# A change to a kernel

A Trainium2 kernel in raw Bass. Each change is traced through the code before it is run; then its result is given, and at the end why.

## The inputs

From the reference program:

~~~python
D_MODEL = 1024
BATCH = 1
SEQ = 256
DEPTH = 2
DEC_BATCH = 1
DEC_SEQ = 256
PAST_LEN = 128
N_EVEN = (DEPTH + 1) // 2
N_ODD = DEPTH // 2
ALPHA = (2.0 * DEPTH) ** 0.25
BETA = (8.0 * DEPTH) ** -0.25
LN_EPS = 1e-5
D_FF = 2816
CONV_W = 4
CONV_PAD_LEFT = 2
ML_WIDTH = D_MODEL
ML_HEADS = 4
ML_DH = ML_WIDTH // ML_HEADS
ML_QKV_BLOCK = 4
ML_NBLK = ML_WIDTH // ML_QKV_BLOCK
ML_CHUNK = 128
LRU_WIDTH = D_MODEL
LRU_BLOCKS = 16
LRU_BDIM = LRU_WIDTH // LRU_BLOCKS
LRU_C = 8.0
HG_HEADS = 8
HG_DH = 128
HG_WIDTH = HG_HEADS * HG_DH
HG_CHUNK = 16
RET_HEADS = 4
RET_DK = 256
RET_DV = 256
RET_QK_WIDTH = RET_HEADS * RET_DK
RET_WIDTH = RET_HEADS * RET_DV
RET_CHUNK = 128
ROPE_BASE = 10000.0
EVEN_SIZES = [ML_WIDTH, ML_WIDTH, LRU_WIDTH, LRU_WIDTH]
ODD_SIZES = [HG_WIDTH] * 5 + [RET_QK_WIDTH, RET_QK_WIDTH, RET_WIDTH, RET_WIDTH]
EVEN_IN = sum(EVEN_SIZES)
ODD_IN = sum(ODD_SIZES)
kernel_name = 'hybrid_bidir_mlstm_rglru_hgrn2_retnet_encoder'
~~~

The reference program's inputs, by name, type and shape:

~~~text
x_prompt: float32 [1, 256, 1024]
x_sample: float32 [1, 256, 1024]
ffn_a_w_in: float32 [2, 1024, 5632]
ffn_a_w_out: float32 [2, 2816, 1024]
ffn_b_w_in: float32 [2, 1024, 5632]
ffn_b_w_out: float32 [2, 2816, 1024]
ln_g: float32 [2, 3, 1024]
ln_b: float32 [2, 3, 1024]
ev_w_in: float32 [1, 1024, 4096]
ev_w_out: float32 [1, 2048, 1024]
ml_conv_w: float32 [1, 4, 1024]
ml_conv_b: float32 [1, 1024]
ml_wq: float32 [1, 256, 4, 4]
ml_wk: float32 [1, 256, 4, 4]
ml_wv: float32 [1, 256, 4, 4]
ml_w_ig: float32 [1, 2, 3072, 4]
ml_b_ig: float32 [1, 2, 4]
ml_w_fg: float32 [1, 2, 3072, 4]
ml_b_fg: float32 [1, 2, 4]
ml_norm_g: float32 [1, 1024]
lru_conv_w: float32 [1, 4, 1024]
lru_conv_b: float32 [1, 1024]
lru_w_a: float32 [1, 2, 16, 64, 64]
lru_b_a: float32 [1, 2, 1024]
lru_w_x: float32 [1, 2, 16, 64, 64]
lru_b_x: float32 [1, 2, 1024]
lru_lambda: float32 [1, 2, 1024]
od_w_in: float32 [1, 1024, 9216]
od_w_out: float32 [1, 2048, 1024]
hg_lb_logits: float32 [2, 1024]
hg_norm_g: float32 [1, 1024]
ret_norm_g: float32 [1, 1024]
~~~

## The kernel

This version passes the check below. Parts that the changes do not touch are left out, as marked.

~~~python
from contextlib import ExitStack
import concourse.bass as bass
import numpy as np
from concourse import mybir
F32 = mybir.dt.float32
F32R = mybir.dt.float32r
U8 = mybir.dt.uint8
ALU = mybir.AluOpType
ACT = mybir.ActivationFunctionType
P = 128
SEQS, L = 2, 256
T = SEQS * L
# ... lines 13 to 15 left out
KD = D // P
# ... lines 17 to 23 left out
EV_SLOTS, OD_SLOTS = 5 * KD, 10 * KD
NH = 4
HT = 2
HG = 8
LEVELS = 7
CW = 32
# ... lines 30 to 36 left out
ROWS = 3 * 32 + NH
# ... lines 38 to 49 left out
def build(nc, a):
    off = [(nc.sbuf_base + 63) // 64 * 64]
    def at(name, shape, dt, where):
        return nc.alloc_sbuf_tensor_at(name, shape, dt, offset=where)
# ... lines 54 to 58 left out
    def sb(name, shape, dt=F32, area=off):
        t = at("sb_" + name, shape, dt, area[0])
        area[0] += size(shape, dt)
        assert area[0] <= nc.sbuf_usable_end, (name, area[0], nc.sbuf_usable_end)
        return t
    w4 = sb("w4", [P, 3, KD, 4])
# ... lines 65 to 72 left out
    con = sb("con", [P, NC - P])
    mean_r = sb("mean_r", [P, P], F32R)
# ... lines 75 to 81 stand in the diff
    gT = sb("gT", [P, SB, ROWS])
    odd_area = [off[0]]
# ... lines 84 to 91 stand in the diff
    free = (max(odd_area[0], ev_area[0]) + 511) // 512 * 512
    fa = [free]
# ... lines 94 to 97 left out
    lt = at("sb_lt", [P, 4, T], F32, fa[0] - 4 * T * 4)
    wgs = sb("wgs", [P, 3, KD, 4 * NH, 4], F32, fa)
# ... lines 100 to 106 left out
    yhB = sb("yhB", [P, KD, T], F32R, ma)
    ylB = sb("ylB", [P, KD, T], F32R, ma)
    q_all = at("sb_q_all", [P, KD, T], F32, free)
    k_all = at("sb_k_all", [P, KD, T], F32, free + KD * T * 4)
    tmp = ma[0]
    va = [tmp]
    vT = sb("vT", [P, NB, D], F32, va)
    e0 = [ev_area[0] - 4 * T * 4]
# ... lines 115 to 122 stand in the diff
    th = sb("th", [P, 2, 2, T], F32, e1)
    la = sb("la", [P, 2, T], F32, e1)
# ... lines 125 to 132 left out
    gi = sb("gi", [ROWS, L], F32, e2)
    gf = sb("gf", [ROWS, L], F32, e2)
    g1 = sb("g1", [ROWS, L], F32, e2)
    g2 = sb("g2", [ROWS, L], F32, e2)
# ... lines 137 to 145 left out
    gst = at("sb_gst", [P, KD, T], F32, yB + KD * T * 4)
    vst = at("sb_vst", [P, KD, NB, P], F32, yB)
# ... lines 148 to 175 left out
    def vc(name, i, n=1):
        return vec[:, bass.ds(VEC[name][0] + i, n)]
# ... lines 178 to 188 left out
    with ExitStack() as ctx:
        ps = ctx.enter_context(nc.psum_tensor("ps", [P, 8, T], F32))
        def sem(name):
            return ctx.enter_context(nc.semaphore("s_" + name))
        const_in, odd_in, out_done = sem("const_in"), sem("odd_in"), sem("out_done")
        x_in = [[sem(f"x_in{q}_{k}") for k in range(0, KD, 2)] for q in range(SEQS)]
        raw_in, bd_in = [sem("raw_in0"), sem("raw_in1")], sem("bd_in")
        hi_done, lo_done, w_used = sem("hi_done"), sem("lo_done"), sem("w_used")
        prep_d, prep_a = sem("prep_d"), sem("prep_a")
# ... lines 198 to 203 stand in the diff
        x_dve, x_act, xh_done, xl_pool, xl_dve = (sem(n) for n in ("x_dve", "x_act", "xh_done", "xl_pool", "xl_dve"))
        scaled = sem("scaled")
        silu_done, glu_done, h_done = sem("silu_done"), sem("glu_done"), sem("h_done")
        um_zero, u_ev, c_lin, c_done, bd_done = sem("um_zero"), sem("u_ev"), sem("c_lin"), sem("c_done"), sem("bd_done")
        q_mm, q_ev = sem("q_mm"), sem("q_ev")
        rows_mm, grow_ev, f_mm, i_mm, neg_done, marg_mm = (
            sem(n) for n in ("rows_mm", "grow_ev", "f_mm", "i_mm", "neg_done", "marg_mm"))
        vt_mm, vt_ev = sem("vt_mm"), sem("vt_ev")
        rows_a, g_done, marg_done, thr_done, gT_mm, gT_ev = (
# ... lines 213 to 219 stand in the diff
        hvar_mm, hvar_in, hrstd_done = sem("hvar_mm"), sem("hvar_in"), sem("hrstd_done")
        mix_done = sem("mix_done")
        lzero, lu_ev, lx_done, lg_mm, gelu_done, lt_done = (
            sem(n) for n in ("lzero", "lu_ev", "lx_done", "lg_mm", "gelu_done", "lt_done"))
        la_done, lw_done, lsq_done, lix_done = (
            sem(n) for n in ("la_done", "lw_done", "lsq_done", "lix_done"))
        a_sig, a_i, a_q, a_kq, a_g, a_vt_mm, a_vt = (
            sem(n) for n in ("a_sig", "a_i", "a_q", "a_kq", "a_g", "a_vt_mm", "a_vt"))
        a_diag_mm, a_diag, a_cp, a_lv_mm, a_up, a_pred = (
            sem(n) for n in ("a_diag_mm", "a_diag", "a_cp", "a_lv_mm", "a_up", "a_pred"))
        a_off_mm, a_off, a_pv, a_sq, a_var, a_vin, a_rstd = (
            sem(n) for n in ("a_off_mm", "a_off", "a_pv", "a_sq", "a_var", "a_vin", "a_rstd"))
        r_q, r_k, rv_ev, rg_ev, rvt_mm, rvt_ev, rqk_mm, ratt_done, rz_ev, rz_done = (
            sem(n) for n in ("r_q", "r_k", "rv_ev", "rg_ev", "rvt_mm", "rvt_ev", "rqk_mm", "ratt_done", "rz_ev",
                             "rz_done"))
        rsq_done = sem("rsq_done")
        kinds = ["ffn", "even", "ffn", "ffn", "odd", "ffn"]
        own = {"ffn": IN_SLOTS, "even": EV_SLOTS, "odd": OD_SLOTS}
# ... lines 238 to 259 left out
        def gelu_of(t):
            return lgl if t < KD - 1 else lg7
# ... lines 262 to 272 left out
        class Slot:
            def __init__(self, n0, i, per, j):
                self.half, self.par = n0 // 2 + (per // 2) * i + j // 2, j % 2
                self.n = 2 * self.half + self.par
        def part(q):
            return slice(q * L, (q + 1) * L)
# ... lines 279 to 283 left out
        def _(sync):
            def load(src, kt, sl):
                sync.wait_ge(hi_done, sl.n + 1)
                sync.wait_ge(lo_done, sl.n + 1)
# ... lines 288 to 299 left out
            for kind, n0, fi in stages:
# ... lines 301 to 303 left out
                elif kind == "even":
# ... lines 305 to 325 left out
                    stream(a["w_evo"], 0, KD, KD, n0 + EV_SLOTS)
# ... lines 327 to 331 left out
            for q in range(SEQS):
                m = SEQS * (len(stages) - 1) + q
                for k in range(KD):
# ... lines 335 to 340 left out
                    sync.dma_start(a["out"][k, :, part(q)], x[:, k, part(q)]).then_inc(out_done, 16)
            sync.wait_ge(out_done, 16 * KD * SEQS)
        @block.gpsimd
        def _(pool):
            pool.sem_inc(lo_done, 2)
            def lo(kt, sl):
                pool.wait_ge(hi_done, sl.n + 3)
                n = kt * P
                pool.tensor_tensor(wl[:, sl.par, 0:n], raw[:, sl.par, 0:n], wh[:, sl.par, 0:n].bitcast(F32),
                                   ALU.subtract).then_inc(lo_done, 1)
            def los(n, kt, n0, last, begun=False, ln=None):
                if begun:
                    lo(kt, Slot(n0, 0, 2, 2))
                with pool.Fori(int(begun), n // 2 - 1) as i:
                    for j in range(1, 3):
                        lo(kt, Slot(n0, i, 2, j))
                lo(kt, Slot(n0, n // 2 - 1, 2, 1))
                if last:
                    if ln is not None:
                        pool.wait_ge(sq_done, KD * ln + KD - 2)
                    lo(last, Slot(n0, n // 2 - 1, 2, 2))
            def low_of_x(n, q, tiles):
                g = SEQS * n + q
                for k in tiles:
# ... lines 365 to 367 left out
                    pool.tensor_tensor(xl[:, k, part(q)], x[:, k, part(q)], xh[:, k, part(q)].bitcast(F32),
                                       ALU.subtract).then_inc(xl_pool, 1)
            def centre(ln, q=0):
                pool.wait_ge(mean_ev, ln + q + 1)
                pool.wait_ge(sq_done, KD * ln + KD - 1 + q)
                for k in SUB_POOL:
                    pool.tensor_tensor(x[:, k, part(q)], x[:, k, part(q)], lt[:, 1, part(q)],
                                       ALU.subtract).then_inc(sub_pool, 1)
            for q in range(SEQS):
                lo(KD, Slot(0, 0, 2, q))
# ... lines 378 to 384 stand in the diff
                more = st < len(stages) - 1
                if kind == "ffn":
                    los(IN_SLOTS, KD, n0, KH, begun=True)
                    los(OUT_SLOTS, KH, n0 + IN_SLOTS, 0)
                elif kind == "even":
                    for j in range(2, 5):
                        lo(KD, Slot(n0, 0, 2, j))
                    pool.wait_ge(um_zero, 1)
                    for t in range(KD):
                        if t >= 2:
                            pool.wait_ge(vt_mm, t - 1)
                        for j in range(2):
                            pool.tensor_tensor(bd[:, t % 2, j, :].rearrange("p (b d) -> p b d", d=4),
                                               w4[:, j + 1, t, None, :].to_broadcast([P, 32, 4]),
# ... lines 399 to 406 stand in the diff
                        lo(KD, Slot(n0, 0, 2, j))
                    los(KD, KD, n0 + EV_SLOTS, KD if more else 0, ln=st)
# ... lines 409 to 412 left out
                if more:
                    if kind == "ffn":
                        lo(KD, Slot(stages[st + 1][1], 0, 2, 0))
# ... lines 416 to 418 left out
                    lo(KD, Slot(stages[st + 1][1], 0, 2, 1))
# ... lines 420 to 424 left out
        def _(pe):
            pe.sem_inc(w_used, 2)
            def proj_late(bank, kt, sl, rh, rl, between=()):
                pe.wait_ge(hi_done, sl.n + 3)
                out = ps[:, bank, :]
                for k in range(kt):
# ... lines 431 to 433 left out
                    if k in between:
                        between[k]()
                pe.wait_ge(lo_done, sl.n + 3)
# ... lines 437 to 439 left out
            def proj(bank, kt, sl, rh, rl, start=True, stop=True, ks=None):
                first, end = ks or (0, kt)
                if first == 0:
                    pe.wait_ge(hi_done, sl.n + 3)
                    pe.wait_ge(lo_done, sl.n + 3)
# ... lines 445 to 460 left out
            def pair(banks, sls, n, rest=None, after_ffn=True):
# ... lines 462 to 468 left out
                def mul(z, q, w, x_, k, start=False, stop=False):
                    return pe.matmul(out[z][:, part(q)], w[:, sls[z].par, k * P:(k + 1) * P], x_[:, k, part(q)],
# ... lines 471 to 473 left out
                def low(q, k):
# ... lines 475 to 486 left out
                pe.wait_ge(lo_done, first.n + 3)
# ... lines 488 to 507 left out
                pe.wait_ge(lo_done, second.n + 3)
# ... lines 509 to 547 left out
            def out_phase(ln, n0, kt, parts, second_half=None):
# ... lines 549 to 581 left out
                def late_half(kh, between):
# ... lines 583 to 589 left out
                    pe.wait_ge(lo_done, sl.n + 3)
# ... lines 591 to 624 left out
                pe.wait_ge(lo_done, sl.n + 3)
# ... lines 626 to 646 left out
                at = (2, 3) if per == 2 else (0, 1)
# ... lines 648 to 652 left out
            def even(n0, st, rest):
# ... lines 654 to 725 left out
                def early_out(f, bank):
                    def y_b(k):
                        if f == 0 and k in (0, KD - 1):
                            pe.wait_ge(mix_done, KD - (k == 0))
                        return yhB[:, k, :]
# ... lines 731 to 749 left out
                def keys_queries(h):
# ... lines 751 to 755 left out
                                               q_all[:, HT * h + z, q * L:(q + 1) * L],
                                               start=z == 0, stop=z == HT - 1)
# ... lines 758 to 773 stand in the diff
                        for q in range(SEQS):
                            for sb_ in range(SB):
                                o = (HT * h + z) * P
                                mm = pe.matmul(ps[:, 4 + z, q * L:(q + 1) * L], vT[:, q * SB + sb_, o:o + P],
                                               att[:, q, sb_, :], start=sb_ == 0, stop=sb_ == SB - 1)
                    mm.then_inc(pv_mm, 1)
# ... lines 780 to 785 stand in the diff
                neg_max(0, 0)
                for b in range(SB):
                    mm = pe.transpose(ps[:, 5, b * P:b * P + ROWS], gi[:, b * P:(b + 1) * P], ident[0:ROWS, 0:ROWS])
                mm.then_inc(gT_mm, 1)
                neg_max(0, 1)
                for h in range(NH):
# ... lines 792 to 801 left out
                    if h == 0:
                        pe.wait_ge(thr_done, 1)
# ... lines 804 to 811 stand in the diff
                            o = q * L + (P if d == 0 else 0)
                            mm = pe.matmul(ps[:, 2 + d, o:o + P], cn("ones"), E[:, q, L:L + P], start=False, stop=True)
# ... lines 814 to 822 left out
            def odd(n0, st, rest):
# ... lines 824 to 838 left out
                def mix(h):
# ... lines 840 to 858 left out
                    for b_ in range(NB):
                        for y in range(0, P, CW):
                            c = slice(b_ * P + y, b_ * P + y + CW)
                            mm = pe.matmul(ps[y:y + CW, 5, c], ks[:, c], hq[:, c], start=True, stop=True)
                    mm.then_inc(a_diag_mm, 1)
                    def level(l):
                        pe.wait_ge(a_cp, LEVELS * h + l + 1)
                        if l == 0:
                            pe.wait_ge(a_pred, LEVELS * h)
                        elif l == 1:
                            pe.wait_ge(a_diag, h + 1)
                        else:
                            pe.wait_ge(a_pred, LEVELS * h + l - 1)
                        W = max(CW, 1 << l)
                        for b_ in range(NB):
                            for y in range(0, P, W):
                                o = b_ * P
                                t0 = o + (y ^ (1 << l) if 1 << l >= CW else y)
# ... lines 877 to 912 left out
                    pe.wait_ge(a_up, LEVELS * h + LEVELS)
                    pe.wait_ge(a_pred, LEVELS * h + LEVELS - 1)
# ... lines 915 to 922 left out
                    pe.wait_ge(a_pred, LEVELS * h + LEVELS)
# ... lines 924 to 998 left out
            for st, (kind, n0, fi) in enumerate(stages):
# ... lines 1000 to 1009 left out
                else:
                    (even if kind == "even" else odd)(n0, st, rest)
                    mixed += MIX_EVEN if kind == "even" else MIX_ODD
                    y_h, y_l = (yhA, ylA) if kind == "even" else (yhB, ylB)
# ... lines 1014 to 1027 left out
        def _(act):
            def split(kt, sl):
                act.wait_ge(raw_in[sl.par], 16 * (sl.half + 1))
                act.wait_ge(w_used, sl.n + 1)
                act.activation(wh[:, sl.par, 0:kt * P], raw[:, sl.par, 0:kt * P], ACT.Copy).then_inc(hi_done, 1)
            def ln_and_exp():
                act.preload_act_table_set("natural_log_exp_and_others")
            def used(sl):
# ... lines 1036 to 1041 stand in the diff
                act.activation(sp[:, 1, :], lam, ACT.Abs).then_inc(prep_a, 1)
                act.wait_ge(prep_a, 1)
                act.activation(sp[:, 1, :], sp[:, 1, :], ACT.Exp, scale=-1.0).then_inc(prep_a, 1)
# ... lines 1045 to 1047 left out
                act.activation(lb[:, 0:2, :], lb[:, 0:2, :], ACT.Exp).then_inc(prep_a, 1)
            def ffn(fi, n0, nxt, ln):
# ... lines 1050 to 1058 left out
                with act.Fori(1, FT // 2 - 1) as i:
# ... lines 1060 to 1066 left out
            def out_splits(n0, kt, nxt, ln, n=OUT_SLOTS, begun=1):
                for j in range(begun, 5):
                    split(kt, Slot(n0, 0, 2, j))
                    if j == n // KD + 1:
                        act.wait_ge(y_done, YN * ln + 3)
                        act.activation(xh[:, 0, :], x[:, 0, :], ACT.Copy).then_inc(centre_in, 1)
                with act.Fori(2, n // 2 - 1) as i:
# ... lines 1074 to 1078 left out
            def layer_norm(ln, kind):
                ffn_, more = kind == "ffn", ln < len(stages) - 1
                def square(q):
                    act.wait_ge(mean_mm, 3 * ln + 2 + q)
                    act.activation(lt[:, 0, part(q)], ps[:, MEAN_BANK[q], part(q)], ACT.Square).then_inc(msq_done, 1)
                def last(q):
                    act.wait_ge(y_done, YN * ln + KD + 2 + q)
                    act.activation(lt[:, 2, part(q)], x[:, KD - 1, part(q)], ACT.Square).then_inc(sq_done, 1)
                def log(q):
                    act.wait_ge(var_in, SEQS * ln + q + 1)
                    act.activation(lt[:, 3, part(q)], lt[:, 3, part(q)], ACT.Ln).then_inc(rstd_done, 1)
                def rstd(q):
                    m = SEQS * ln + q
                    act.wait_ge(rstd_done, 2 * m + 1)
                    act.activation(ps[:, VAR_BANK[q], part(q)], lt[:, 3, part(q)], ACT.Exp, scale=-0.5).then_inc(rstd_done, 1)
                def tile(q, k):
                    m = SEQS * ln + q
                    x_k, h_k, b = x[:, k, part(q)], xh[:, k, part(q)], vc("ln_b", ln * KD + k)
# ... lines 1097 to 1102 left out
                    elif more:
                        act.wait_ge(x_dve, len(BY_DVE) * m + upto(BY_DVE, k))
                        act.activation(h_k, x_k, ACT.Copy).then_inc(xh_done, 1)
# ... lines 1106 to 1109 left out
                act.activation(lt[:, 1, part(0)], ps[:, MEAN_BANK[0], part(0)], ACT.Copy).then_inc(mean_ev, 1)
# ... lines 1111 to 1126 left out
                if not more:
                    act.wait_ge(var_mm, SEQS * ln + 2)
                    act.activation(lt[:, 1, part(1)], ps[:, MEAN_BANK[1], part(1)], ACT.Copy).then_inc(mean_ev, 1)
                for k in range(KD):
                    tile(1, k)
            def head_rstd(c, r):
# ... lines 1133 to 1136 left out
                act.activation(r, r, ACT.Exp, scale=-0.5).then_inc(hrstd_done, 1)
            def even(n0):
                def sl(j):
                    return Slot(n0, 0, 2, j)
                def query_out(t):
                    act.wait_ge(q_mm, t + 1)
                    act.activation(q_all[:, t, :], ps[:, Q_BANK, :], ACT.Copy, scale=1.0 / 16.0).then_inc(q_ev, 1)
                def value_out(t):
                    act.wait_ge(vt_mm, t + 1)
                    v = vT[:, :, t * P:(t + 1) * P]
                    if t >= KD - 2:
                        act.activation(v, blocks(ps[:, v_bank(t), :]), ACT.Copy).then_inc(vt_ev, 1)
                        return
                    act.activation(v.rearrange("p b (i c) -> p i b c", i=2),
                                   ps[:, 2:0:-1, 0:NB * 64].rearrange("p i (b c) -> p i b c", b=NB),
                                   ACT.Copy).then_inc(vt_ev, 1)
# ... lines 1153 to 1155 left out
                def gelu(t):
# ... lines 1157 to 1159 left out
                    act.activation(gelu_of(t)[:], ps[:, 2 if t < KD - 1 else 1, :], ACT.Gelu_apprx_tanh).then_inc(gelu_done, 1)
                def decay(t, between=None):
                    act.wait_ge(lt_done, 4 * t + 2)
                    for d in range(2):
                        act.activation(la[:, d, :], th[:, 0, d, :], ACT.Exp,
# ... lines 1165 to 1167 left out
                    if between:
                        between()
# ... lines 1170 to 1173 left out
                def lru_in(t):
# ... lines 1175 to 1179 left out
                    act.activation(lum[:, :, 2:2 + L], seqs(ps[:, 1, :]), ACT.Copy).then_inc(lu_ev, 1)
                def gates(t):
                    for g in range(2):
                        if t >= 1:
                            act.wait_ge(sum_out if g else scan_done, t)
                        for d in range(2):
# ... lines 1186 to 1191 stand in the diff
                def inner_in(t):
                    used(sl(ev_m(t)))
# ... lines 1194 to 1198 left out
                    act.activation(um[:, t % 2, :, 2:2 + L], seqs(ps[:, 0, :]), ACT.Copy).then_inc(u_ev, 1)
# ... lines 1200 to 1213 left out
                def row_copies():
                    act.wait_ge(rows_mm, 1)
                    act.activation(grow[:], ps[:, 6, 0:L], ACT.Copy).then_inc(grow_ev, 1)
                    query_out(KD - 1)
                for t in range(1, KD):
# ... lines 1219 to 1229 left out
                    value_out(t - 1)
                    if last:
                        act.preload_act_table(ACT.Silu)
                        gates(t)
                        silu(t)
                        decay(t, row_copies)
# ... lines 1236 to 1241 stand in the diff
                        if t + 1 in early:
                            inner_in(t + 1)
# ... lines 1244 to 1247 left out
                act.activation(g1[:], ps[0:ROWS, 3, 0:L], ACT.Abs, bias=gb[0:ROWS, 1:2]).then_inc(rows_a, 1)
                ln_and_exp()
                act.wait_ge(rows_a, 1)
                act.activation(g1[:], g1[:], ACT.Exp, scale=-1.0).then_inc(rows_a, 1)
                act.wait_ge(rows_a, 2)
                act.activation(g2[:], g1[:], ACT.Ln, bias=1.0).then_inc(rows_a, 1)
# ... lines 1254 to 1261 left out
                act.wait_ge(scan_done, KD)
                gate(1, 0)
                split(KD, sl(28))
                act.wait_ge(gT_mm, 1)
                act.activation(gT[:], ps[:, 5, 0:SB * P].rearrange("p (b r) -> p b r", b=SB)[:, :, 0:ROWS],
# ... lines 1267 to 1273 stand in the diff
                        act.activation(E[:], E[:], ACT.Exp).then_inc(e_done, 1)
                    for n in EV_GAP1[h]:
# ... lines 1276 to 1292 left out
                    act.activation(k_all[:, HT * h:HT * h + HT, :], ps[:, 4:6, :], ACT.Copy).then_inc(hv_done, 1)
                head_rstd(NH - 1, rs[:])
            def odd(n0):
# ... lines 1296 to 1299 left out
                def value(h):
# ... lines 1301 to 1303 left out
                    act.activation(hi_[:], ps[:, 3, :], ACT.Copy).then_inc(a_i, 1)
# ... lines 1305 to 1324 left out
                def root(h):
# ... lines 1326 to 1328 left out
                    act.activation(hrs[:], hrs[:], ACT.Exp, scale=-0.5).then_inc(a_rstd, 1)
                def mix(h):
# ... lines 1331 to 1333 left out
                    act.activation(hvt[:], blocks(ps[:, 3, :]), ACT.Copy).then_inc(a_vt, 1)
                    for l in range(LEVELS):
                        if l == 0:
                            act.wait_ge(a_kq, h + 1)
                        else:
                            act.wait_ge(a_up, LEVELS * h + l)
                        if l >= 2:
                            act.wait_ge(a_lv_mm, LEVELS * h + l - 1)
                        KQ_l = KQ[:, l % 2, :, :]
                        act.activation(halves(KQ_l, 1 << l)[0], halves(Lo[:], 1 << l)[0], ACT.Copy)
                        act.activation(halves(KQ_l, 1 << l)[1], halves(Up[:], 1 << l)[1], ACT.Copy).then_inc(a_cp, 1)
                        if l == 0:
                            ahead(od_slot(h, 0))
                        elif l == 2:
                            ahead(od_slot(h, 1))
                            act.activation(rv[:], ps[:, 4, :], ACT.Copy).then_inc(rv_ev, 1)
# ... lines 1350 to 1353 left out
                        elif l == 4:
                            ahead(od_slot(h, 3))
                            act.activation(gst[:, h, :], ps[:, 3, :], ACT.Copy).then_inc(rg_ev, 1)
                            act.wait_ge(rvt_mm, h + 1)
                            act.activation(vst[:, h, :, :], blocks(ps[:, 4, :]), ACT.Copy).then_inc(rvt_ev, 1)
# ... lines 1359 to 1370 left out
                    act.activation(hat[:, 1, :, :], blocks(ps[:, 5, :]), ACT.Copy).then_inc(a_off, 1)
# ... lines 1372 to 1383 left out
                def ret(r):
# ... lines 1385 to 1393 left out
                    act.activation(rhv[:], o, ACT.Copy).then_inc(hv_done, 1)
# ... lines 1395 to 1403 left out
            for q in range(SEQS):
                for k in range(KD):
                    act.wait_ge(x_in[q][k // 2], 16)
                    act.activation(xh[:, k, part(q)], x[:, k, part(q)], ACT.Copy).then_inc(xh_done, 1)
# ... lines 1408 to 1421 left out
        def _(dve):
            steps = [0]
            def step(ins, n=None):
                steps[0] += 1
                ins.then_inc(step_done, 1)
                dve.wait_ge(step_done, steps[0] + loop[0])
# ... lines 1428 to 1437 left out
            def constants():
# ... lines 1439 to 1443 left out
                dve.tensor_tensor(lb[:, 1, :], l1, lb[:, 2, :], ALU.subtract).then_inc(prep_d, 1)
# ... lines 1445 to 1464 left out
            def ffn(fi, n0):
                n_ = FT // 2
                with dve.Fori(0, n_) as i, passes(i, n_, 2):
                    for b in range(2):
# ... lines 1469 to 1476 left out
                        dve.tensor_tensor(hl[:, bass.ds(j, 1), :].rearrange("p a t -> p (a t)"), hf[:, b, :],
                                          hh_j.bitcast(F32), ALU.subtract).then_inc(h_done, 1)
# ... lines 1479 to 1526 left out
            def layer_norm(ln, kind, slots):
                ffn_, more = kind == "ffn", ln < len(stages) - 1
                own_, zero = KD - len(SUB_POOL), ps[:, VAR_BANK[0], part(1)]
                def last(q):
# ... lines 1531 to 1535 left out
                    dve.tensor_tensor(x7, x7, ps[:, 5 - q, part(q)], ALU.add).then_inc(y_done, 1)
                def variance(q):
# ... lines 1538 to 1540 left out
                    dve.scalar_tensor_tensor(lt[:, 3, part(q)], ps[:, VAR_BANK[q], part(q)], EPS, lt[:, 0, part(q)],
                                             ALU.add, ALU.subtract).then_inc(var_in, 1)
                def sub(q, k):
                    x_k = x[:, k, part(q)]
                    dve.tensor_tensor(x_k, x_k, ps[:, MEAN_BANK[q], part(q)], ALU.subtract).then_inc(sub_done, 1)
# ... lines 1546 to 1557 left out
                def low(q, k):
# ... lines 1559 to 1578 left out
                low(0, LOW_DVE[0])
                low(0, LOW_DVE[1])
                dve.wait_ge(rstd_done, 2 * (SEQS * ln + 1) + 2)
                for k in range(KD):
                    tile(1, k)
                    if k == LOW_DVE[0] + 2:
                        low(1, LOW_DVE[0])
                low(1, LOW_DVE[1])
                dve.wait_ge(scaled, KD * (SEQS * ln + 2))
            def low_of_x(n, q, k):
# ... lines 1589 to 1592 left out
                dve.tensor_tensor(xl[:, k, part(q)], x[:, k, part(q)], xh[:, k, part(q)].bitcast(F32),
                                  ALU.subtract).then_inc(xl_dve, 1)
# ... lines 1595 to 1597 left out
            def head_norm(c, v, r, g, tile, z_, yh, yl):
# ... lines 1599 to 1606 left out
                dve.tensor_tensor(yl[:, bass.ds(tile, HT), :], v, y_h.bitcast(F32),
                                  ALU.subtract).then_inc(mix_done, 1)
# ... lines 1609 to 1611 left out
            def conv(src, dst, w, b, t):
                for j in range(4):
# ... lines 1614 to 1619 left out
                        ins = dve.tensor_scalar(dst[:], src[:, :, 0:L], wj, None, ALU.mult)
                    if j < 3:
# ... lines 1622 to 1627 stand in the diff
                dve.memset(um[:], 0.0).then_inc(um_zero, 1)
                root, ix = th[:, 0, :, :], th[:, 1, :, :]
# ... lines 1630 to 1633 left out
                def scans(t):
                    for q in range(SEQS):
                        c = slice(q * L, (q + 1) * L)
                        dve.tensor_tensor_scan(ix[:, 0, c], la[:, 0, c], root[:, 0, c], 0.0, ALU.mult, ALU.add)
                        ins = dve.tensor_tensor_scan(ix[:, 1, c][:, ::-1], la[:, 1, c][:, ::-1],
# ... lines 1639 to 1652 stand in the diff
                    dve.wait_ge(lu_ev, t + 1)
                    if t >= 1:
                        dve.wait_ge(lg_mm, 4 * t)
                    conv(lum, lx, "lru_cw", "lru_cb", t).then_inc(lx_done, 1)
                def value_centre(h):
# ... lines 1658 to 1661 left out
                    step(dve.tensor_tensor(v, v, vmean[:, :, None].to_broadcast([P, NB, HT * P]), ALU.subtract))
                def lo(j):
                    sl = Slot(n0, 0, 2, j)
                    if j == 5:
                        dve.wait_ge(lo_done, sl.n + 2)
                    dve.wait_ge(hi_done, sl.n + 3)
                    dve.tensor_tensor(wl[:, sl.par, 0:KD * P], raw[:, sl.par, 0:KD * P],
                                      wh[:, sl.par, 0:KD * P].bitcast(F32), ALU.subtract).then_inc(lo_done, 1)
                lru_conv(0)
                for t in range(KD):
                    if t >= 1:
# ... lines 1673 to 1678 stand in the diff
                    dve.scalar_tensor_tensor(ix[:, 0, :], ix[:, 0, :], 1.0, x_, ALU.add, ALU.mult)
                    dve.scalar_tensor_tensor(ix[0:64, 1, :], ix[0:64, 1, :], 1.0, x_[64:P], ALU.add, ALU.mult)
# ... lines 1681 to 1683 left out
                    if t < KD - 1:
                        lru_conv(t + 1)
                        lo(3 * t + 5)
                    if t in (2, 4):
                        value_centre(t // 2 - 1)
# ... lines 1689 to 1698 stand in the diff
                dve.wait_ge(rows_a, 3)
                step(dve.tensor_tensor(gf[:], gf[:], g2[:], ALU.subtract))
                def scan(dst, d0, d1, op0, op1):
                    for d in range(2):
                        def way(t_):
                            return t_ if d == 0 else t_[:, ::-1]
                        r = slice(2 * CW * d, 2 * CW * d + CW + NH)
# ... lines 1706 to 1723 stand in the diff
                    dve.wait_ge(w_used, Slot(n0, 0, 2, n).n + 3)
                    dve.scalar_tensor_tensor(x[:, f, :], x[:, f, :], ALPHA, ps[:, (n + 1) % 2, :], ALU.mult,
# ... lines 1726 to 1733 left out
                for h in range(NH):
                    for d, E in enumerate((Ef, Eb)):
                        dve.wait_ge(mb_mm, 4 * h + 3 + d)
                        for q in range(SEQS):
                            own_, other = (0, 1) if d == 0 else (1, 0)
                            row = CW * (2 * d + q) + h
                            full, part = gT[:, own_, row:row + 1], gT[:, other, row:row + 1]
                            dve.scalar_tensor_tensor(E[:, q, 0:L], ps[:, 2 + d, q * L:(q + 1) * L], full,
                                                     tri[:, d * L:(d + 1) * L], ALU.add, ALU.min)
                            o = q * L + (P if d == 0 else 0)
                            m = 0 if d == 0 else L + P
# ... lines 1745 to 1750 stand in the diff
                    for d, E in enumerate((Ef, Eb)):
                        dve.wait_ge(e_done, 2 * h + d + 1)
# ... lines 1753 to 1757 left out
                    for d, E in enumerate((Ef, Eb)):
                        dve.wait_ge(abs_done, 2 * h + d + 1)
                        dve.wait_ge(marg_mm, 4 * h + 3 + d)
# ... lines 1761 to 1787 left out
            def odd(n0):
# ... lines 1789 to 1808 left out
                def out_of(h):
# ... lines 1810 to 1813 left out
                    dve.tensor_tensor(ylA[:, h, :], ho[:], yhA[:, h, :].bitcast(F32),
                                      ALU.subtract).then_inc(mix_done, 1)
# ... lines 1816 to 1825 left out
                def mix(h):
                    def pred(l):
                        dve.wait_ge(a_lv_mm, LEVELS * h + l + 1)
                        dve.copy_predicated(hat[:, 0, :, :], pmask[:, l, None, :].to_broadcast([P, NB, P]),
                                            blocks(ps[:, 6 - l % 2, :])).then_inc(a_pred, 1)
                        dve.wait_ge(a_pred, LEVELS * h + l + 1)
                    for l in range(LEVELS):
                        B, cur, nxt_ = 1 << l, (TA, TB)[l % 2], (TB, TA)[l % 2]
                        n = T // B
                        dve.wait_ge(a_cp, LEVELS * h + l + 1)
                        pairs = cur[:, :, 0:n].rearrange("p r (n two) -> p r n two", two=2)
                        low, high = pairs[:, :, :, 0], pairs[:, :, :, 1]
                        lo_, up_ = halves(Lo[:], B)[0], halves(Up[:], B)[1]
                        dve.tensor_tensor(lo_, lo_, spread(high[:, 0:2, :], B), ALU.mult)
                        dve.tensor_tensor(up_, up_, spread(low[:, 1:3, :], B), ALU.mult).then_inc(a_up, 1)
# ... lines 1841 to 1886 left out
                def ret(r):
                    c, more = NH + r, r < NH - 1
                    dve.wait_ge(rqk_mm, r + 1)
                    for st in range(SB):
                        o = 2 * L + 3 * P * r + P * (1 - st)
                        at = 4 if r == 0 else 6
# ... lines 1893 to 1931 left out
def _host_constants():
# ... lines 1933 to 1947 left out
    pmask = np.zeros((P, LEVELS, P), np.float32)
    for l in range(LEVELS):
        pmask[:, l, :] = (s >> (l + 1) == t >> (l + 1)) & (s >> l != t >> l)
    sel = np.zeros((ROWS, NH, P), np.float32)
# ... lines 1952 to 1971 left out
def _layout(v):
# ... lines 1973 to 2000 left out
    f, at = odo[0::2], 5 + 7 * HG - 1
    od = np.concatenate([od[:at]] + [w for r in range(NH) for w in (od[at + 4 * r:at + 4 * r + 4], f[2 * r:2 * r + 2])])
    every = list(range(KD))
    con, pmask, sel, gsel, odc = _host_constants()
# ... lines 2005 to 2009 left out
    vec = np.concatenate([cols(v[n]) for n in (
        "ln_g", "ln_b", "ml_conv_w", "ml_conv_b", "ml_norm_g", "lru_conv_w", "lru_conv_b", "lru_b_a", "lru_b_x",
        "lru_lambda", "hg_lb_logits", "hg_norm_g", "ret_norm_g")], 1)
    w4 = np.stack([v[n].reshape(KD, P, 4) for n in ("ml_wq", "ml_wk", "ml_wv")]).transpose(2, 0, 1, 3)
# ... lines 2014 to 2016 left out
    gb = np.zeros((P, 2), np.float32)
# ... lines 2018 to 2042 left out
~~~

## The check

Each version is built for the chip and then run in the instruction-level simulator with its race detector on. The run must end, and the outputs must be finite and agree with the reference within bounds. A version can fail by a data race, a semaphore race, a deadlock, NaN or inf, wrong values, a read of memory that it has not written, or a refusal by the build. The simulator fills memory that was never written with NaN and refuses most reads of bytes that still belong to an earlier tile.

## Change 1, to the kernel above

~~~diff
--- before.py
+++ after.py
@@ -75,7 +75,7 @@
     vec = sb("vec", [P, NV])
     pmask = sb("pmask", [P, LEVELS, P], U8)
     gb = sb("gb", [P, 2])
-    sel = sb("sel", [ROWS, NH, P])
+    sel = sb("sel", [ROWS, NH, P], F32R)
     sp = sb("sp", [P, 3, 2 * KD])
     hbias = sb("hbias", [P, 4 * KD])
     lb = sb("lb", [P, 3, KD])
@@ -84,8 +84,9 @@
     odc = sb("odc", [P, NO], F32, odd_area)
     vmean = sb("vmean", [P, NB], F32, odd_area)
     ev_area = [off[0]]
-    negM = sb("negM", [ROWS, L], F32, ev_area)
-    thr = sb("thr", [ROWS, L], F32, ev_area)
+    negH = sb("negH", [ROWS, L], F32R, ev_area)
+    thr = at("sb_thr", [ROWS, L], F32, ev_area[0])
+    thrL = sb("thrL", [ROWS, L], F32R, ev_area)
     ev_area[0] = off[0] + 4 * T * 4
     mask_f = at("sb_mask_f", [P, LEVELS, P], F32, off[0])
     mean_f = at("sb_mean_f", [P, P], F32, off[0] + LEVELS * P * 4)
@@ -115,8 +116,12 @@
     cv = sb("cv", [P, SEQS, L], F32, e0)
     bd = sb("bd", [P, 2, 2, P], F32, e0)
     assert e0[0] >= off[0] + (LEVELS + 1) * P * 4
+    sel_f = at("sb_sel_f", [ROWS, NH, P], F32, e0[0])
     gw = sb("gw", [P, 2, 2, CW], F32, e0)
+    thrH = at("sb_thrH", [ROWS, L], F32R, e0[0])
     grow = sb("grow", [P, L], F32, e0)
+    e0[0] = max(e0[0], ev_area[0] - 4 * T * 4 + (LEVELS + 1) * P * 4 + NH * P * 4)
+    negL = sb("negL", [ROWS, L], F32R, e0)
     gsel = sb("gsel", [P, 2, P], F32, e0)
     assert e0[0] <= ev_area[0]
     e1 = [va[0]]
@@ -198,6 +203,7 @@
         step_done = sem("step_done")
         y_done, mean_mm, sum_done, sq_done = sem("y_done"), sem("mean_mm"), sem("sum_done"), sem("sq_done")
         centre_in, mean_r_in = sem("centre_in"), sem("mean_r_in")
+        sel_in, margin_hi = sem("sel_in"), sem("margin_hi")
         var_mm, var_in, rstd_done = sem("var_mm"), sem("var_in"), sem("rstd_done")
         half_mm = sem("half_mm")
         msq_done, mean_ev, sub_done, sub_pool = sem("msq_done"), sem("mean_ev"), sem("sub_done"), sem("sub_pool")
@@ -213,7 +219,7 @@
             sem(n) for n in ("rows_a", "g_done", "marg_done", "thr_done", "gT_mm", "gT_ev"))
         mb_mm, part_in, qk_mm, t_done, e_done, s_done = (
             sem(n) for n in ("mb_mm", "part_in", "qk_mm", "t_done", "e_done", "s_done"))
-        scan_done, sum_out = sem("scan_done"), sem("sum_out")
+        scan_done, sum_out, yh_done = sem("scan_done"), sem("sum_out"), sem("yh_done")
         den_mm, abs_done, dmax_done, att_done, z_done = (
             sem(n) for n in ("den_mm", "abs_done", "dmax_done", "att_done", "z_done"))
         pv_mm, hv_done, hsq_done = (sem(n) for n in ("pv_mm", "hv_done", "hsq_done"))
@@ -378,7 +384,7 @@
                 low_of_x(0, q, LOW_POOL)
             pool.dma_start(con[:], a["con"][:, 0:NC - P]).then_inc(const_in, 16)
             pool.dma_start(mean_f[:], a["con"][:, NC - P:NC]).then_inc(const_in, 16)
-            for t, name in ((vec, "vec"), (mask_f, "pmask"), (w4, "w4"), (wgs, "wgs"), (gb, "gb"), (sel, "sel"),
+            for t, name in ((vec, "vec"), (mask_f, "pmask"), (w4, "w4"), (wgs, "wgs"), (gb, "gb"), (sel_f, "sel"),
                             (wkr, "wkr"), (gsel, "gsel")):
                 pool.dma_start(t[:], a[name]).then_inc(const_in, 16)
             for st, (kind, n0, fi) in enumerate(stages):
@@ -399,8 +405,9 @@
                                                cn("bd")[:, :, None].to_broadcast([P, 32, 4]), ALU.mult)
                         pool.tensor_copy(gw[:, t % 2, :, 0:4 * NH],
                                          wf[:, :, t, :, :].rearrange("p c y n -> p c (y n)")).then_inc(bd_done, 1)
-                    pool.wait_ge(lo_done, Slot(n0, 0, 2, 3 * KD).n + 2)
-                    with pool.Fori(3 * KD // 2, EV_SLOTS // 2 - 1) as i:
+                    pool.wait_ge(lo_done, Slot(n0, 0, 2, 3 * KD + 5).n + 2)
+                    lo(KD, Slot(n0, 0, 2, 3 * KD + 5))
+                    with pool.Fori(3 * KD // 2 + 3, EV_SLOTS // 2 - 1) as i:
                         for j in range(2):
                             lo(KD, Slot(n0, i, 2, j))
                     for j in range(EV_SLOTS - 2, EV_SLOTS + 1):
@@ -758,16 +765,22 @@
                     mm.then_inc(qk_mm, 1)
                 def neg_max(h, q):
                     pe.wait_ge(mb_mm, 4 * h + 2 * q)
-                    for d in range(2):
-                        y = CW * (2 * d + q)
-                        pe.matmul(ps[:, 2 + d, part(q)], sel[y:y + NH, h, :], negM[y:y + NH, :], start=True,
-                                  stop=True).then_inc(mb_mm, 1)
+                    for low, rows in enumerate((negH, negL)):
+                        for d in range(2):
+                            y = CW * (2 * d + q)
+                            mm = pe.matmul(ps[:, 2 + d, part(q)], sel[y:y + NH, h, :], rows[y:y + NH, :],
+                                           start=not low, stop=low > 0)
+                            if low:
+                                mm.then_inc(mb_mm, 1)
                 def margin(h, q):
                     pe.wait_ge(marg_mm, 4 * h + 2 * q)
-                    for d in range(2):
-                        y = CW * (2 * d + q)
-                        pe.matmul(ps[:, 4 + d, part(q)], sel[y:y + NH, h, :], thr[y:y + NH, :], start=True,
-                                  stop=True).then_inc(marg_mm, 1)
+                    for low, rows in enumerate((thrH, thrL)):
+                        for d in range(2):
+                            y = CW * (2 * d + q)
+                            mm = pe.matmul(ps[:, 4 + d, part(q)], sel[y:y + NH, h, :], rows[y:y + NH, :],
+                                           start=not low, stop=low > 0)
+                            if low:
+                                mm.then_inc(marg_mm, 1)
                 def values(h):
                     pe.wait_ge(att_done, h + 1)
                     for z in range(HT):
@@ -780,6 +793,7 @@
                 keys_queries(0)
                 pe.wait_ge(gelu_done, KD)
                 of_x(1, sl(ev_at("z10")))
+                pe.wait_ge(sel_in, 1)
                 pe.wait_ge(neg_done, 1)
                 pe.wait_ge(vt_ev, KD)
                 pe.wait_ge(z_done, 1)
@@ -804,8 +818,9 @@
                         pe.wait_ge(gT_ev, 1)
                     else:
                         pe.wait_ge(hv_done, h)
+                    for q in range(SEQS):
+                        margin(h, q)
                     for d, E in enumerate((Ef, Eb)):
-                        margin(h, d)
                         pe.wait_ge(s_done, 2 * h + d + 1)
                         for q in range(SEQS):
                             pe.matmul(ps[:, 2 + d, q * L:(q + 1) * L], cn("ones"), E[:, q, 0:L], start=True, stop=False)
@@ -1036,6 +1051,7 @@
                 act.wait_ge(w_used, sl.n + 3)
             def constants():
                 act.wait_ge(const_in, 16 * 10)
+                act.activation(sel[:], sel_f[:], ACT.Copy).then_inc(sel_in, 1)
                 act.activation(mean_r[:], mean_f[:], ACT.Copy).then_inc(mean_r_in, 1)
                 act.wait_ge(mean_r_in, 1)
                 lam = vc("lam", 0, 2 * KD)
@@ -1186,6 +1202,9 @@
                             act.wait_ge(lg_mm, 4 * t + 2 * g + d + 1)
                             act.activation(th[:, g, d, :], ps[:, LRU_BANKS[2 * g + d], :], ACT.Tanh, scale=0.5,
                                            bias=hbias[:, (2 * g + d) * KD + t:(2 * g + d) * KD + t + 1]).then_inc(lt_done, 1)
+                def rounded(t):
+                    act.wait_ge(sum_out, t + 1)
+                    act.activation(yhB[:, t, :], gelu_of(t)[:], ACT.Copy).then_inc(yh_done, 1)
                 def silu(t):
                     act.wait_ge(c_lin, t + 1)
                     act.activation(seqs(k_all[:, t, :]), cv[:], ACT.Silu, bias=vc("ml_cb", t)).then_inc(c_done, 1)
@@ -1236,6 +1255,7 @@
                         decay_root(t)
                     else:
                         gates(t)
+                        rounded(t - 1)
                         decay(t)
                         split(KD, sl(ev_g(t) + 2))
                         decay_root(t)
@@ -1267,7 +1287,9 @@
                                ACT.Copy).then_inc(gT_ev, 1)
                 ln_and_exp()
                 act.wait_ge(marg_done, 1)
-                act.activation(thr[:], thr[:], ACT.Exp).then_inc(thr_done, 1)
+                act.activation(thrH[:], thr[:], ACT.Exp).then_inc(margin_hi, 1)
+                act.wait_ge(margin_hi, 1)
+                act.activation(thr[:], thr[:], ACT.Exp).then_inc(margin_hi, 1)
                 for h in range(NH):
                     for d, E in enumerate((Ef, Eb)):
                         act.wait_ge(t_done, 2 * h + d + 1)
@@ -1622,6 +1644,7 @@
                         step(ins)
                 return ins
             def even(n0):
+                dve.wait_ge(sel_in, 1)
                 dve.memset(lbd[:], 0.0)
                 step(dve.memset(gw[:], 0.0))
                 dve.memset(lum[:], 0.0).then_inc(lzero, 1)
@@ -1639,14 +1662,19 @@
                                                      root[:, 1, c][:, ::-1], 0.0, ALU.mult, ALU.add)
                     ins.then_inc(scan_done, 1)
                     dve.wait_ge(scan_done, t + 1)
-                def recurrent_out(t):
+                def recurrent_out(t, between=()):
                     dve.tensor_tensor(ix[0:64, 0, :], ix[0:64, 0, :], ix[64:P, 1, :], ALU.add)
                     step(dve.tensor_tensor(ix[64:P, 0, :], ix[64:P, 0, :], ix[0:64, 1, :], ALU.add))
                     dve.wait_ge(gelu_done, t + 1)
                     out = gelu_of(t)
                     dve.tensor_tensor(out[:], ix[:, 0, :], out[:], ALU.mult).then_inc(sum_out, 1)
                     dve.wait_ge(sum_out, t + 1)
-                    step(dve.tensor_copy(yhB[:, t, :], out[:]))
+                    for j in between:
+                        lo(j)
+                    if t < KD - 2:
+                        dve.wait_ge(yh_done, t + 1)
+                    else:
+                        step(dve.tensor_copy(yhB[:, t, :], out[:]))
                     dve.tensor_tensor(ylB[:, t, :], out[:], yhB[:, t, :].bitcast(F32),
                                       ALU.subtract).then_inc(mix_done, 1)
                 def lru_conv(t):
@@ -1673,6 +1701,8 @@
                         dve.wait_ge(c_done, t)
                     dve.wait_ge(u_ev, t + 1)
                     conv(um[:, t % 2, :, :], cv, "ml_cw", None, t).then_inc(c_lin, 1)
+                    if t == KD - 1:
+                        lo(3 * KD)
                     dve.wait_ge(lt_done, 4 * t + 4)
                     dve.wait_ge(lx_done, t + 1)
                     x_ = lx[:].rearrange("p s t -> p (s t)")
@@ -1689,10 +1719,8 @@
                     if t < KD - 1:
                         scaled_input(t)
                         scans(t)
-                        recurrent_out(t)
-                        if t < KD - 2:
-                            lo(3 * t + 6)
-                            lo(3 * t + 7)
+                        recurrent_out(t, (3 * t + 6, 3 * t + 7) if t < KD - 2 else ())
+                lo(3 * KD + 1)
                 scaled_input(KD - 1)
                 dve.wait_ge(rows_a, 1)
                 step(dve.tensor_scalar(gf[:], ps[0:ROWS, 3, 0:L], gb[0:ROWS, 1:2], 0.0, ALU.add, ALU.min))
@@ -1706,18 +1734,22 @@
                         ins = dve.tensor_tensor_scan(way(dst[r, :]), d0(r, way), way(d1[r, :]), 0.0, op0, op1)
                     return ins
                 step(scan(g2, lambda r, way: cn("ones")[r, 0:1].to_broadcast([CW + NH, L]), gf, ALU.mult, ALU.add))
+                lo(3 * KD + 2)
                 dve.wait_ge(i_mm, 1)
                 dve.scalar_tensor_tensor(gi[:], ps[0:ROWS, 4, 0:L], gb[0:ROWS, 0:1], g2[:], ALU.add,
                                          ALU.subtract).then_inc(g_done, 1)
                 dve.wait_ge(g_done, 1)
                 step(scan(g1, lambda r, way: way(gi[r, :]), gi, ALU.max, ALU.max))
-                dve.tensor_scalar(negM[:], g1[:], -1.0, None, ALU.mult).then_inc(neg_done, 1)
-                dve.wait_ge(neg_done, 1)
-                step(dve.tensor_tensor(thr[:], negM[:], g2[:], ALU.subtract))
+                step(dve.tensor_scalar(negH[:], g1[:], -1.0, None, ALU.mult))
+                dve.scalar_tensor_tensor(negL[:], g1[:], -1.0, negH[:].bitcast(F32), ALU.mult,
+                                         ALU.subtract).then_inc(neg_done, 1)
+                step(dve.scalar_tensor_tensor(thr[:], g1[:], -1.0, g2[:], ALU.mult, ALU.subtract))
                 dve.tensor_scalar(thr[:], thr[:], 88.0, None, ALU.min).then_inc(marg_done, 1)
                 dve.wait_ge(marg_done, 1)
+                lo(3 * KD + 3)
                 scans(KD - 1)
                 recurrent_out(KD - 1)
+                lo(3 * KD + 4)
                 dve.wait_ge(gT_ev, 1)
                 def early_out(f):
                     n = ev_at(f"f{f}")
@@ -1745,6 +1777,9 @@
                             ins = dve.scalar_tensor_tensor(E[:, q, L:L + P], ps[:, 2 + d, o:o + P], part,
                                                            tri[:, m:m + P], ALU.add, ALU.min)
                         ins.then_inc(t_done, 1)
+                    if h == 0:
+                        dve.wait_ge(margin_hi, 2)
+                        dve.tensor_tensor(thrL[:], thr[:], thrH[:].bitcast(F32), ALU.subtract).then_inc(thr_done, 1)
                     if h >= 1:
                         square_sum(h - 1, q_all[:, HT * (h - 1):HT * h, :])
                     dve.wait_ge(qk_mm, h + 1)
~~~

### Trace

1. Hunks in order.
- `sel` becomes F32R.
- `negM` is split into `negH` and `negL`. `thr` and `thrL` share an address.
- `sel_f`, `thrH` and `negL` enter the e0 area, and `gsel` moves.
- New semaphores are `sel_in`, `margin_hi` and `yh_done`.
- The `sel` DMA now targets `sel_f`.
- Pool starts its late `lo` at slot 29, and DVE takes slots 24 to 28.
- `neg_max` (banks 2, 3) and `margin` (banks 4, 5) become two-pass. PE waits `sel_in`, and both margins come before the `s_done` waits.
- ACT gains the `sel` copy, `rounded(t-1)` and `thrH`.
- DVE waits `sel_in`, reorders `recurrent_out`, writes `negH`, `negL` and `thrL`, and increments `thr_done`.

2. Addresses, relative to off[0]. A row buffer takes L*4 = 1024 B.
- `negH` is 0..1024. `thr` and `thrL` are both 1024..2048.
- In e0, `cv` is 0..2048 and `bd` 2048..4096. The staged `mask_f` and `mean_f` end at 4096, so the old assertion is met exactly.
- `sel_f` is 4096..6144, `gw` 4096..4608, and `thrH` and `grow` 4608..5632.
- The max gives 6144, so `negL` is 6144..7168 and `gsel` 7168..8192.
- The final assertion compares 8192 with 8192 and holds.
- The startup DMAs to `mean_f`, `sel_f` and `gsel` do not overlap.

3. Can `gw` overwrite `sel_f` before it is copied? ACT waits `const_in` 160, and the pool issues exactly ten DMAs: con, mean_f and eight in the loop. ACT then copies all of `sel_f` into `sel`. DVE's `even` begins with `dve.wait_ge(sel_in, 1)` ahead of `memset(gw[:], 0.0)`. The pool's `gw` copies wait `um_zero`, a later DVE increment. `grow` comes later still. PE waits `sel_in` before its first printed use of `sel`. The staging is ordered.

4. Does `thrH` overwrite a live `grow`? DVE waits `i_mm` 1 before `g_done`, and `marg_done` follows. ACT waits `marg_done` before writing `thrH`. The Trainium skill's TensorE page says matmuls complete in program order, so a row matmul issued before the `i_mm` one has finished too. The PE lines with those matmuls are left out. The waits are those the code shows.

5. Row arithmetic.
- `negH` is the rounded -g1, drained by `step`. `negL` = -g1 - negH, then `neg_done`.
- `thr` = -g1 - g2 equals the old negM - g2. A `step` separates it from the min with 88.
- Rows 36..63 are not covered by the scan into `g1`. They hold ACT results written over all of `g1`, so they are finite and initialised.
- ACT writes `thrH` = exp(thr) and waits `margin_hi` 1. It then exponentiates `thr` in place, reaching 2. DVE waits 2 and writes `thrL` = thr - thrH in place.
- exp(88) is about 1.7e38, below the fp32 maximum. No inf - inf appears.

6. `neg_max` for h=0. For q=0 it waits `mb_mm` 0. The high pair starts banks 2 and 3 from rows 0 and 64, and the low pair accumulates, giving counts 1 and 2. For q=1 it waits 2, which covers every q=0 write in each bank before row tiles 32 and 96 use those banks. The bank-wide clearing of bits comes after the q=0 group is complete. Counts 3 and 4 mark banks 2 and 3 complete, as DVE's `4*h+3+d` expects. For h=3 the waits are 12 and 14 and the end is 16. There is no lost sum and no row-tile collision.

7. Can both early margins overwrite a live half of banks 4 and 5? For h=0 PE has passed `gT_ev`; for later heads it has passed `hv_done` h, the copy of both banks. The old `margin(h,0)` already wrote both banks there. `margin(h,1)` waits `marg_mm` 4h+2. DVE reads bank 4 at 4h+3 and bank 5 at 4h+4. `values(h)` waits `att_done`. The banks stay separated.

8. Does moving `thr_done` to DVE close a cycle? DVE needs `mb_mm` 3 and 4, which PE issues before its head loop. It also needs `margin_hi` 2, which ACT issues after `marg_done` and before any `t_done` wait. PE waits `thr_done`, and only afterwards `s_done`. PE's `thr_done` wait orders `thrH` as well, through DVE. No cycle.

9. Slots. Old DVE: t=0 gives 5, 6, 7; t=5 gives 20, 21, 22; t=6 gives 23. New DVE adds 24, 25, 26, 27 and 28. Pool waits `lo_done` n0+29+2, which is the value after slot 28 (n0+28+3), then does 29. `Fori(15, 19)` gives 30..37, and the tail gives 38, 39, 40. Nothing is missed or doubled, and the increments of the two engines are ordered. `hi_done` n+3 implies ACT saw `w_used` n+1, so slot n-2 of `wl` is free.

10. Can DVE block in the new `lo` calls? `lo(28)` needs `split(28)`. ACT puts that after `scan_done` KD, which DVE's `scans(KD - 1)` has already supplied, and before ACT's `gT_mm` wait. `split(27)` must precede it in slot order, so it stands ahead of the `scan_done` wait; `lo(27)` precedes the scans. Splits 24 to 26 are in left-out lines. No printed wait makes them depend on later DVE work.

11. `rounded`. ACT iteration t=1 does `gates(1)`, which already waits `sum_out` 1, then `rounded(0)`. DVE, inside `recurrent_out(0)`, has incremented `sum_out` and done slots 6 and 7, then waits `yh_done` 1. `lru_conv(1)`, which feeds `gates(1)`, came before. Middle trip t=4: `rounded(3)` matches `yh_done` 4. The last are `rounded(5)` at t=6 and DVE's wait for 6. Tiles 6 and 7 use DVE's own copy.

12. Could ACT, before `gates(t)`, wait for DVE work after `recurrent_out(t-1)`? A `silu(t)` there would need `c_lin` t+1 and close a cycle, as could a `gelu(t)` waiting on `mix_done`. Lines 1219 to 1229 are left out. The common part uses `value_out(t - 1)`, and the last trip has its own `silu(t)` after gates; whether there is a silu lagging by one in the common trips can only be guessed, since those lines are left out. No cycle is shown.

13. `yhB` visibility: ACT writes after `sum_out`, DVE waits `yh_done` and increments `mix_done`, and PE reads after `mix_done`. That chain is complete.

14. F32R operands are paired in each new matmul. `sel`, `negH`, `negL`, `thrH` and `thrL` are all written by ACT or DVE under F32R names. Every operand is in SBUF.

15. Weighing. The riskiest new access is DVE's read of `yhB` after ACT's copy, closed by `dve.wait_ge(yh_done, t + 1)`. The remaining doubt is deadlock through unseen ACT ordering. The printed lines forecast a pass.

Verdict before the run: it passes the check (chance of passing: 80 in 100).

### Result

The version passed the check.

## Why change 1 passed

A near version deadlocked:

~~~text
DeadlockException: Deadlock detected!
simulate(): machine quiescent with 46 timeline(s) still parked — deadlock:
  core 0 I-11204: parked on SemWait { wait: SyncWait { sync_type: semaphore, id: 147, ant_name: Some("s_c_lin"), wait_mode: sem_ge_imm, wait_value: Some(8), wait_reg: None }, receive_overhead_ns: 8 }
  core 0 I-13569: parked on SemWait { wait: SyncWait { sync_type: semaphore, id: 174, ant_name: Some("s_yh_done"), wait_mode: sem_ge_imm, wait_value: Some(7), wait_reg: None }, receive_overhead_ns: 7 }
[cut]
~~~

From that version to this one:

~~~diff
--- before.py
+++ after.py
@@ -1252,5 +1252,4 @@
                         gates(t)
                         silu(t)
-                        rounded(t - 1)
                         decay(t, row_copies)
                         decay_root(t)
@@ -1673,5 +1672,5 @@
                     for j in between:
                         lo(j)
-                    if t < KD - 1:
+                    if t < KD - 2:
                         dve.wait_ge(yh_done, t + 1)
                     else:
~~~

The easiest place to break is the yhB copy handed from DVE to ACT. DVE runs `recurrent_out(6)` before trip 7, and in trip 7 it issues `conv(um[:, t % 2, :, :], cv, "ml_cw", None, t).then_inc(c_lin, 1)`, the eighth `c_lin` increment. ACT's last trip runs `silu(t)`, whose wait is `act.wait_ge(c_lin, t + 1)`, value 8.

In the near version `if t < KD - 1` made DVE wait for `yh_done` 7 inside `recurrent_out(6)`, while the only supplier, `rounded(t - 1)`, stood behind `silu(t)` on ACT. The message counts 46 parked timelines, and its printed part shows these two waits: `s_c_lin` at 8 and `s_yh_done` at 7. Each lies ahead of the increment that the other needs. This pairing follows from the code and the message.

The passing line is `if t < KD - 2`. Tile 6 takes `step(dve.tensor_copy(yhB[:, t, :], out[:]))`, so DVE goes on to trip 7, and the last ACT trip has no `rounded`. For tiles 0 to 5, ACT's `gates(t)` needs `sum_out` t, which DVE increments before its `yh_done` wait. `rounded(t - 1)` then releases DVE, up to value 6. The rule, from the code, is that a wait must not precede on its own queue the work that its supplier needs first.

On a chip. No chip run of this version is shown, and a pass in the simulator leaves that open.

The trace in hindsight. Steps 11 and 12 decided it. Step 11 recounts correctly: `rounded(5)` in trip 6 meets the wait for 6, and tiles 6 and 7 are copied by DVE. Step 12 named the cycle type, a `silu(t)` needing `c_lin` t+1 ahead of `rounded`, but never joined the last trip's printed `silu(t)` to the bound `KD - 2`, which is what keeps the cycle out.

Step 12's silu "lagging by one" was a guess over left-out lines, and steps 4 and 10 also rest partly on such lines. Step 2 lists `negH` and `cv` at the same start without discussing lifetimes. The pass settles, for the simulator, the doubts about ACT order in the common trips and about splits 24 to 26.

To carry over. When a copy moves to another engine and the first engine then waits for it, check in every trip, the special last one included, that the supplier's queue has nothing ahead of the copy that needs later work of the waiting engine.
